# A change to a kernel

A Trainium2 kernel in Tile. Each change is traced through the code before it is run; then its result is given, and at the end why.

## The inputs

From the reference program:

~~~python
D_MODEL = 1024
BATCH = 1
SEQ = 4096
DEPTH = 1
MIX_WIDTH = D_MODEL
A_WIDTH = MIX_WIDTH // 2
A_HEADS = 4
A_HEAD_DIM = A_WIDTH // A_HEADS
CHUNK = 128
CONV_K = 5
B_WIDTH = MIX_WIDTH - A_WIDTH
B_HEAD_DIM = 64
B_Q_HEADS = B_WIDTH // B_HEAD_DIM
B_KV_HEADS = 2
Q_PER_KV = B_Q_HEADS // B_KV_HEADS
WINDOW = 128
BLOCK = 128
N_BUCKETS = 32
MAX_DISTANCE = 128
EPS = 1e-6
NEG_INF = -1e30
IN_COLS = (2 * A_WIDTH + A_WIDTH + A_WIDTH + A_WIDTH + 4 * A_HEADS
           + B_WIDTH + 2 * B_KV_HEADS * B_HEAD_DIM + B_WIDTH)
kernel_name = 'hybrid_mlstm_swa_parallel_heads'
_drawn_inputs = setup_inputs
def setup_inputs(seed: int = 0) -> dict:
    key = jax.random.key(seed)
    ks = jax.random.split(key, 12)
    f32 = jnp.float32
    x = jax.random.normal(ks[0], (BATCH, SEQ, D_MODEL), f32)
    norm_w = 1.0 + 0.02 * jax.random.normal(ks[1], (DEPTH, D_MODEL), f32)
    w_in = jax.random.normal(ks[2], (DEPTH, D_MODEL, IN_COLS), f32) * (D_MODEL ** -0.5)
    conv_w = jax.random.normal(ks[3], (DEPTH, CONV_K, 2 * A_WIDTH), f32) * (CONV_K ** -0.5)
    conv_b = 0.02 * jax.random.normal(ks[4], (DEPTH, 2 * A_WIDTH), f32)
    ig_b = 0.1 * jax.random.normal(ks[5], (DEPTH, 2 * A_HEADS), f32)
    fg_b = (jnp.tile(jnp.linspace(3.0, 6.0, A_HEADS, dtype=f32), 2)[None, :]
            + 0.1 * jax.random.normal(ks[6], (DEPTH, 2 * A_HEADS), f32))
    gate_b = jnp.concatenate([ig_b, fg_b], axis=-1)
    mhn_w = 1.0 + 0.02 * jax.random.normal(ks[7], (DEPTH, A_WIDTH), f32)
    sink = 0.5 * jax.random.normal(ks[8], (DEPTH, B_Q_HEADS), f32)
    rel_bias = 0.5 * jax.random.normal(ks[9], (N_BUCKETS, B_Q_HEADS), f32)
    w_out = jax.random.normal(ks[10], (DEPTH, MIX_WIDTH, D_MODEL), f32) * (MIX_WIDTH ** -0.5)
    final_norm_w = 1.0 + 0.02 * jax.random.normal(ks[11], (D_MODEL,), f32)
    return {'x': x, 'norm_w': norm_w, 'w_in': w_in, 'conv_w': conv_w, 'conv_b': conv_b,
            'gate_b': gate_b, 'mhn_w': mhn_w, 'sink': sink, 'rel_bias': rel_bias,
            'w_out': w_out, 'final_norm_w': final_norm_w}
def setup_inputs(seed=0):
    import zlib
    import numpy as np
    out = dict(_drawn_inputs(seed))
    spreads = {}
    factors = {'norm_w': 3.337,
     'conv_b': 46.183,
     'mhn_w': 23.536,
     'sink': 64.0,
     'rel_bias': 3.081,
     'final_norm_w': 8.004}
    for name, (base, spread) in spreads.items():
        noise = np.random.default_rng([zlib.crc32(name.encode()), seed]).standard_normal(out[name].shape)
        drawn = base * np.exp(spread * noise) if base else spread * noise
        out[name] = jnp.asarray(drawn.astype(out[name].dtype))
    for name, factor in factors.items():
        out[name] = (out[name] * factor).astype(out[name].dtype)
    return out
~~~

## The kernel

This version passes the check below. Parts that the changes do not touch are left out, as marked.

~~~python
import math
from contextlib import ExitStack
import numpy as np
import concourse.bass as bass
import concourse.tile as tile
from concourse import mybir
from concourse.masks import make_identity
F32 = mybir.dt.float32
F32R = mybir.dt.float32r
BF16 = mybir.dt.bfloat16
AF = mybir.ActivationFunctionType
ALU = mybir.AluOpType
PSUM = bass.MemoryType.PSUM
DRAM = bass.MemoryType.DRAM
S = 4096
D = 1024
KT = 8
NH = 4
NCH = 32
# ... lines 20 to 23 left out
def f32(ap):
    return ap.bitcast(F32)
class Ctx:
    pass
def setup(nc, tc, A, es):
    c = Ctx()
    c.nc, c.tc, c.A, c.es = nc, tc, A, es
    c.cp = es.enter_context(tc.tile_pool(name="const", bufs=1))
    c.wp = es.enter_context(tc.tile_pool(name="wgt", bufs=12))
    c.xp = es.enter_context(tc.tile_pool(name="xbuf", bufs=14))
    dp = es.enter_context(tc.tile_pool(name="dram", bufs=1, space=DRAM))
    pp = []
    nb = {"pj": 3, "a": 2, "b": 2, "c": 1}
    c.ps = lambda tag, shape, name: pp[-1].tile(shape, F32, tag=tag, bufs=c.nb[tag], name=name)
    c.nb = nb
    c.psum_es = None
    def psum(nb):
        if c.psum_es is not None:
            c.psum_es.close()
        c.psum_es = ExitStack()
        c.nb = nb
# ... lines 45 to 51 stand in the diff
    c.w_d = dp.tile([2, NCH, NH, 128], F32, name="w_d")
    c.q_d = dp.tile([NCH, 128, 512], F32, name="q_d")
    c.k_d = dp.tile([NCH, 128, 512], F32, name="k_d")
    c.kf_d = dp.tile([NCH, 128, 516], F32, name="kf_d")
    c.v_d = dp.tile([NCH, 128, 516], F32, name="v_d")
    c.cb_d = dp.tile([NCH, 128, 516], F32, name="cb_d")
    c.rs_d = dp.tile([16, 256], F32, name="rs_d")
# ... lines 59 to 66 stand in the diff
    c.nhalf = c.cp.tile([128, 4], F32, name="nhalf")
    nc.gpsimd.memset(c.nhalf, -0.5)
# ... lines 69 to 73 left out
def xtile(c, shape, dt, name):
    return c.xp.tile(shape, dt, tag="x4", name=name)
# ... lines 76 to 78 left out
    st = xtile(c, [128, nk, ncol], F32, name)
    c.nc.sync.dma_start(st, src)
    return st
def load_split(c, dst_h, dst_l, src, k0, nk, ncol, name, scales=None, st=None):
    nc = c.nc
    st = stage(c, src, nk, ncol, name) if st is None else st
# ... lines 85 to 91 left out
def behind(c, ins):
    return c.tc.issue_after(ins.ins) if ins is not None else ExitStack()
def cost(w, f):
    f.cost = w
    return f
# ... lines 97 to 109 left out
    for at, p in sorted(pieces, key=lambda z: z[0]):
# ... lines 111 to 117 left out
    wh, wl, xh, xl = ops
    nc.tensor.matmul(out, wl, xh, start=first, stop=False)
    nc.tensor.matmul(out, wh, xl, start=False, stop=False)
    nc.tensor.matmul(out, wh, xh, start=False, stop=last)
# ... lines 122 to 124 left out
def pass1(c):
    nc, tc, A = c.nc, c.tc, c.A
    NB = 16
    with ExitStack() as es:
        wk = es.enter_context(tc.tile_pool(name="p1", bufs=1, reuse_waits="tile"))
        x_in, LAST = {}, {}
# ... lines 131 to 149 left out
        def norm_both(b):
            norm_sq(b)
            ss, xs = SS.pop(b)
            with tc.high_priority(offset=EV):
                rstd = wk.tile([128, 2], F32, tag="rstd", bufs=2, name=f"rstd{b}")
                nc.vector.tensor_scalar(rstd, ss, 1.0 / D, EPS, ALU.mult, ALU.add)
                ins = nc.gpsimd.tensor_tensor(out=rstd, in0=rstd, in1=c.nhalf[:, 0:2], op=ALU.pow)
# ... lines 157 to 173 left out
        RAW, RSB = {}, {}
# ... lines 175 to 182 left out
        def load_raw(b, h):
            if b >= NB:
                return
            t = xtile(c, [128, 4, 256], F32, f"xraw{b}_{h}")
            LAST["raw"] = nc.sync.dma_start(t, A["xt"][b, :, 4 * h:4 * h + 4, :])
            RAW.setdefault(b, []).append(t)
        def norm_rows(b, after=None):
# ... lines 190 to 200 left out
        def spread(b):
# ... lines 202 to 204 left out
            with behind(c, LAST.get("at")):
                LAST["rsb"] = nc.sync.dma_start(RSB[b], c.rs_d[b].partition_broadcast(128))
        def scale_raw(b):
            with behind(c, LAST.get("pool")):
# ... lines 209 to 214 stand in the diff
                x = RAW[b][kk // 2][:, 2 * (kk % 2):2 * (kk % 2) + 2, :]
                xt = xtile(c, [128, 2, 2, 258], F32R, f"xT{b}_{kk}")
# ... lines 217 to 233 stand in the diff
        rbx = ohb[0:33, 1040:1168]
        nc.gpsimd.memset(rb[32:33, :], 1.0)
        nc.scalar.dma_start(oh, A["onehot"])
        nc.scalar.dma_start(rb[0:32, :], A["rel_bias"])
# ... lines 238 to 288 left out
        KK, Q, V, XT, ST = {}, {}, {}, {}, {}
# ... lines 290 to 301 left out
                st = wk.tile([128, 4], F32, tag="st", bufs=4, name=f"st{sl}")
# ... lines 303 to 329 left out
        PT, AB, OP = {}, {}, {}
# ... lines 331 to 355 left out
                AB[n] = wk.tile([128, 4, 128], F32, tag="ab", bufs=1, name=f"ab{n}")
# ... lines 357 to 379 left out
            def unit(kk):
                tp = c.ps("pj", [128, 2, 256], f"xtp{b}_{kk}")
                for k in range(2):
                    for i in range(2):
                        nc.tensor.transpose(tp[:, k, i * 128:(i + 1) * 128],
                                            xs[i][:, (2 * kk + k) * 128:(2 * kk + k + 1) * 128], c.ident)
                xt = xtile(c, [128, 2, 2, 258], F32R, f"xT{b}_{kk}")
                with tc.high_priority(offset=EV):
                    LAST["cast"] = nc.scalar.copy(xt[:, :, 0, 2:], tp)
                    nc.vector.tensor_tensor(out=xt[:, :, 1, 2:], in0=tp, in1=f32(xt[:, :, 0, 2:]), op=ALU.subtract)
                put(b, kk, xt)
# ... lines 391 to 394 left out
        def kproj(b):
            R = {}
# ... lines 397 to 421 left out
        def vproj(b):
            R = {}
# ... lines 424 to 427 left out
                    R[i] = c.ps("pj", [128, 2, 144], f"vp{n}")
# ... lines 429 to 451 left out
        def qproj(b):
            R = {}
            Q[b] = []
            def unit(m, k, j):
                if k == 0 and j == 0:
                    R["x"] = views(b)
                    R[m] = c.ps("pj", [128, 256], f"qp{b}_{m}")
                (xh, xl), qp = R["x"], R[m]
                w, x = ((1, xh), (0, xl), (0, xh))[j]
                nc.tensor.matmul(qp, wq[k // 2][:, k % 2, w, m * 128:m * 128 + 128], x[k],
                                 start=(k == 0 and j == 0), stop=(k == KT - 1 and j == 2))
                if k < KT - 1 or j < 2:
                    return
                qv = qp.rearrange("p (c q) -> p c q", c=4)
                qt = wk.tile([128, 4, 2, 64], F32R, tag="q", bufs=6, name=f"q{b}_{m}")
                with tc.high_priority(offset=EV):
                    for z in range(2):
                        a = slice(z * 64, z * 64 + 64)
                        o = slice(64 - z * 64, 128 - z * 64)
                        LAST["q"] = nc.scalar.activation(qt[a, :, z, :], qv[a], AF.Copy, scale=0.125)
                    for z in range(2):
                        a = slice(z * 64, z * 64 + 64)
                        o = slice(64 - z * 64, 128 - z * 64)
                        nc.vector.scalar_tensor_tensor(qt[o, :, z, :], qv[a], 0.125, f32(qt[a, :, z, :]),
                                                       ALU.mult, ALU.subtract)
                Q[b].append(qt)
# ... lines 478 to 497 left out
            def unit(n, k, j):
                if k == 0 and j == 0:
                    R[n] = c.ps("pj", [128, 512], f"v2p{n}")
                    if n % 2:
                        T[n // 2] = xtile(c, [128, 2, NH, 129], F32, f"v2t{n}")
                        nc.gpsimd.memset(T[n // 2][:, :, :, 128:129], 1.0)
                h, l = xview7(c, n, k)
                a, m = ((l, 0), (h, 1), (h, 0))[j]
                nc.tensor.matmul(R[n], a, c.w2[0][k // 2][:, k % 2, m, :], start=(k == 0 and j == 0),
                                 stop=(k == KT - 1 and j == 2))
                if k < KT - 1 or j < 2:
                    return
                t = c.v2[n] = T[n // 2][:, n % 2]
                nc.scalar.copy(t[:, :, 0:128], R[n].rearrange("p (h d) -> p h d", h=NH))
                nc.sync.dma_start(c.v_d[n], t.rearrange("p h d -> p (h d)"))
# ... lines 513 to 553 left out
        for b in range(NB - 3):
            if b:
                spread(b + 3)
            with behind(c, rsb3 if b == 1 else None):
                load_rows(b + 4)
            s1 = slot(4 * b + 1)
            A1 = slot(4 * b) + [lambda: norm_rows(b + 4, LAST["act"])]
            A1 += s1[:5] + [lambda: scale_raw(b + 3)] + s1[5:]
# ... lines 562 to 568 stand in the diff
        c.x7 = XT
        pieces = []
        for sl in range(4 * (NB - 3), 4 * NB):
            pieces += slot(sl)
        pieces += [(lambda i=i: att_o(2 * NCH - 1, i)) for i in range(3)]
        hooks = [(2 + 6 * i, lambda i=i: w2_piece(i)) for i in range(16)]
        hooks += [(p, lambda i=i: gate1(c, wk, i)) for i, p in enumerate((52, 54, 55, 57, 58, 60, 64))]
        hooks.sort(key=lambda h: h[0])
        hooks += [(100, lambda: gate2(c, wk)), (113, lambda: gate3(c, wk))]
        for p, f in hooks[::-1]:
            pieces.insert(p, f)
# ... lines 580 to 585 stand in the diff
    c.nc.vector.scalar_tensor_tensor(w[:, k % 2, 1, :], st, s, f32(w[:, k % 2, 0, :]), ALU.mult, ALU.subtract)
def xview7(c, n, k):
    t = c.x7[n // 2][k // 2]
    cs = slice(2 + (n % 2) * 128, 130 + (n % 2) * 128)
# ... lines 590 to 596 left out
        for t, nm in ((cw, "conv_w"), (cb, "conv_b")):
# ... lines 598 to 604 left out
        nc.scalar.activation(e, e, AF.Exp, scale=-1.0)
# ... lines 606 to 642 left out
    for out, src in ((cm[:, 0], a[:, 0]), (backwards(cm[:, 1]), backwards(a[:, 1]))):
        nc.vector.tensor_tensor_scan(out, src, src, -3.0e38, ALU.max, ALU.max)
    cl = c.cp.tile([128, 16], F32, name="cl")
    for i, src in enumerate((b[:, 0, 127:128], b[:, 1, 0:1], cm[:, 0, 127:128], cm[:, 1, 0:1])):
# ... lines 647 to 688 left out
    dp = c.ps("b", [128, 256], "dp")
# ... lines 690 to 723 left out
def load_xt(c, b, off, name, k):
    nc = c.nc
    t0 = b * 512
    lo = max(t0 - off, 0)
    z = lo - (t0 - off)
# ... lines 729 to 735 stand in the diff
    return bass.AP(tensor=t.tensor, offset=t.offset + n + 2 * g * NCH,
                   ap=[t.ap[0], [NCH, 2], [128 + NCH - 1 - 2 * n, 2]])
def pass2(c):
    nc, tc, A = c.nc, c.tc, c.A
    with ExitStack() as es:
        wk = es.enter_context(tc.tile_pool(name="p2", bufs=1, reuse_waits="tile"))
# ... lines 742 to 745 left out
        for j in range(4):
            wqs.append(wk.tile([128, 2, 512], F32, tag="kt", bufs=4, name=f"w2s2{j}"))
# ... lines 748 to 753 left out
        wk.tile([128, NH, 129], F32, tag="v", bufs=4, name="v2_")
        wk.tile([128, 2, 4, 128], F32R, tag="kt", bufs=4, name="kt_")
        C0 = wk.tile([128, NH, 129], F32, tag="C", bufs=2, name="C_init")
        nc.gpsimd.memset(C0, 0.0)
        CB, HL, XB = {NCH - 1: C0}, {}, {}
        VS, KTS, WV, KF, US = dict(c.v2), {}, {}, {}, {}
        def xv(b, k, lo, hi):
            if b < 7:
                return XB[b][k][:, 0, lo:hi], XB[b][k][:, 1, lo:hi]
# ... lines 763 to 795 stand in the diff
                if k == 0 and j == 0:
                    US["v", n] = c.ps("pj", [128, 512], f"v2p{n}")
                vp = US["v", n]
                h, l = xv(b, k, 2 + i * 128, 130 + i * 128)
                a, m = ((l, 0), (h, 1), (h, 0))[j]
                nc.tensor.matmul(vp, a, wv[k // 2][:, k % 2, m, :], start=(k == 0 and j == 0),
                                 stop=(k == KT - 1 and j == 2))
                if k < KT - 1 or j < 2:
                    return
                vt = wk.tile([128, NH, 129], F32, tag="v", bufs=4, name=f"v2_{n}")
                nc.gpsimd.memset(vt[:, :, 128:129], 1.0)
                nc.scalar.copy(vt[:, :, 0:128], vp.rearrange("p (h d) -> p h d", h=NH))
                nc.sync.dma_start(c.v_d[n], vt.rearrange("p h d -> p (h d)"))
                VS[n] = vt
            return [(lambda k=k, j=j: unit(k, j)) for k in range(KT) for j in range(3)]
        def qkproj(b, m):
# ... lines 812 to 815 left out
            R = {}
            def unit(lo, hi, k, j):
# ... lines 818 to 843 left out
                th = wk.tile([128, 512], F32, tag="th", bufs=1, name=f"th{b}_{m}")
                c.qth = nc.scalar.activation(th, acc, AF.Tanh)
                nc.vector.scalar_tensor_tensor(acc, th, 1.0, acc, ALU.add, ALU.mult)
                dst = c.k_d if m >= 4 else c.q_d
                nc.sync.dma_start(dst[4 * b:4 * b + 4, :, h * 128:h * 128 + 128].rearrange("n p t -> p n t"),
                                  acc.rearrange("p (n t) -> p n t", n=4))
                if m >= 4:
                    KTS[b, h] = acc
            return [[[(lambda z=z: unit(*z)) for z in [(lo, hi, k, j) for j in range(3)]] for k in range(KT)]
# ... lines 853 to 864 stand in the diff
            ps = [qkproj(7, m) for m in (1, 2, 3)]
            xb = lambda k: cost(0.0, lambda: XB.setdefault(6, []).append(load_xt(c, 6, 2, "xb", k)))
            out = [u for p in ps for u in flat(p[:-1])]
            out += [xb(k) for k in range(4)]
            for k in range(KT):
# ... lines 870 to 894 left out
        def kvmm(n, hh):
# ... lines 896 to 899 left out
                CB[n - 1] = wk.tile([128, NH, 129], F32, tag="C", bufs=2, name=f"C{n}")
                KF[n] = wk.tile([128, NH, 129], F32, tag="kf", bufs=2, name=f"kf{n}")
            Cn, kf = CB[n - 1], KF[n]
            kv = c.ps("ab"[hh % 2], [128, 2, 129], f"kv{n}_{hh}")
            kt, (wh, wl) = KTS[b, hh], WV[n]
            three_k(nc, kv, (kt[:, 0, i, :], kt[:, 1, i, :], wh[:, hh], wl[:, hh]), True, True)
            c.kfc = nc.scalar.copy(kf[:, hh, :], kv[:, 0, :])
            c.cst = nc.vector.scalar_tensor_tensor(
                Cn[:, hh, :], C[:, hh, :], c.decay[:, 1, hh, NCH - 1 - n:NCH - n], kv[:, 1, :],
                ALU.mult, ALU.add)
# ... lines 910 to 936 stand in the diff
                    gate4(c)
                    rnorm(c)
# ... lines 939 to 945 left out
            fill = flat(qkproj(b, 0))
            if b == 7:
                fill.append(cost(0.0, lambda: (gate5(c), weigh(n3))))
# ... lines 949 to 982 stand in the diff
    xT = c.XZ
    R, nxt = {}, []
    def unit(pr, k, i):
        if k == 0:
            R[i] = c.ps("pj", [128, 512], f"zbp{b}_{2 * pr + i}")
        ps = R[i]
        g = 2 * pr + i
        w = wb[k // 2][:, k % 2, :, g * 128:g * 128 + 128]
        three_k(nc, ps, (w[:, 0, :], w[:, 1, :], xT[k][:, 0, :], xT[k][:, 1, :]), k == 0, k == KT - 1)
        if pr and i and b < 7:
            nxt.append(load_xt(c, b + 1, 0, "xc", k))
            c.XZ = nxt
        if k < KT - 1:
            return
        t, at = tiles(f"{b}_{g}")
        nc.sync.dma_start(at, c.at_d[4 * b:4 * b + 4, :, g * 128:g * 128 + 128].rearrange("n p t -> p n t"))
        tv = t.rearrange("p n t -> p (n t)")
        nc.scalar.activation(tv, ps, AF.Tanh, scale=0.5)
        nc.vector.scalar_tensor_tensor(tv, tv, 1.0, ps, ALU.add, ALU.mult)
        nc.vector.tensor_mul(tv, tv, at.rearrange("p n t -> p (n t)"))
        nc.gpsimd.dma_start(c.y_d[4 * b:4 * b + 4, :, 4 + g, :].rearrange("n p t -> p n t"), t)
    if pairs:
        seq = [(pr, k, i) for pr in range(2) for k in range(KT) for i in range(2)]
    else:
        seq = [(pr, k, i) for pr in range(2) for i in range(2) for k in range(KT)]
    return [(lambda z=z: unit(*z)) for z in seq]
def pass3(c):
# ... lines 1010 to 1038 stand in the diff
            load_split(c, w[:, :, 0, :], w[:, :, 1, :], win_src(c, 2 * j, 2, 2560, 512), 2 * j, 2, 512, f"w3s{j}")
            c.w3.append(w)
        def decays(n):
# ... lines 1042 to 1044 left out
            for d in range(2):
# ... lines 1046 to 1048 left out
                with behind(c, TZ.get("t")):
                    for h in range(NH):
                        nc.scalar.activation(e[:, d, h, :], e[:, d, h, :], AF.Exp, bias=tmone(c, 0, d, h, n),
                                             scale=-1.0)
        def scores(n):
            L = Ls[n]
            e = L["e"]
            sp = c.ps("c", [128, NH, 128], f"S{n}")
            for h in range(NH):
                nc.tensor.matmul(sp[:, h, :], L["k"][:, h, :], L["q"][:, h, :], start=True, stop=True)
# ... lines 1059 to 1065 stand in the diff
        def weigh_q(n):
            if n >= NCH:
                return
# ... lines 1069 to 1075 stand in the diff
            num = NUM[n, h // 2]
            for d in range(2):
                out = num[:, i, d * 129:d * 129 + 129]
                nc.tensor.matmul(out, L["w"][:, d, h, :], C[:, h, d, :], start=True, stop=False)
# ... lines 1080 to 1085 left out
            hs = HS[n]
# ... lines 1087 to 1097 left out
            to, zs = OZ["o", n], OZ["z", n]
# ... lines 1099 to 1105 left out
            for h in range(NH):
                nc.vector.scalar_tensor_tensor(hs[:, h, :], hs[:, h, :], ss[:, h:h + 1], zs[:, h, :],
# ... lines 1108 to 1201 stand in the diff
            while n and stream:
                u = stream.pop(0)
# ... lines 1204 to 1246 stand in the diff
            interleave(fill, pieces)
    tail(c)
def out_prep(c, wk, t):
    nc, A = c.nc, c.A
    st = [xtile(c, [128, D], F32, f"wos{t}_{i}") for i in range(2)]
# ... lines 1252 to 1254 left out
        nc.scalar.activation(st[i], st[i], AF.Copy, scale=c.ws[:, t:t + 1] if i == 0 else 0.5)
# ... lines 1256 to 1264 left out
    for i, src in enumerate((b11, t2, b21, t1, t3)):
        out_split(c, wk, i, t, src)
def out_late(c, wk, t):
    st = xtile(c, [128, 2, 512], F32, f"wol{t}")
# ... lines 1269 to 1284 left out
        nc, A = c.nc, c.A
        self.c, self.wk, self.j = c, wk, j
# ... lines 1287 to 1304 left out
        c, wk, j = self.c, self.wk, self.j
# ... lines 1306 to 1317 left out
        nc, wk, j = self.c.nc, self.wk, self.j
# ... lines 1319 to 1331 left out
        src = (lambda: a11, lambda: self.s2, lambda: a12, lambda: self.s1, lambda: self.s[:, 0],
               lambda: self.s[:, 1], lambda: a22)[i]()
# ... lines 1334 to 1340 left out
        split = j == NCH // 2 - 1 and i == 6
        a, w = self.ops[i], c.w4[i]
        for lo, hi in ((0, 256), (256, 512)) if split else ((0, 512),):
            p = self.b[lo] = c.ps("pj", [128, 512], f"o{i}_{j}_{lo}")[:, 0:hi - lo]
# ... lines 1345 to 1352 left out
        nc, wk, j = self.c.nc, self.wk, self.j
# ... lines 1354 to 1357 left out
        def add(x, v):
            self.dve = nc.vector.tensor_add(x, p, v)
# ... lines 1360 to 1401 left out
    nc, tc, A = c.nc, c.tc, c.A
    c.psum({"pj": 8})
    with ExitStack() as es:
        wk = es.enter_context(tc.tile_pool(name="p4", bufs=1, reuse_waits="tile"))
        c.w4 = [[] for _ in range(7)]
        c.act = None
        c.ws = wk.tile([128, 4], F32, name="ws")
# ... lines 1409 to 1451 left out
        LAST = {}
# ... lines 1453 to 1476 left out
        after = OutPair(c, wk, 1)
# ... lines 1478 to 1502 left out
def body(nc, tc, A):
    with ExitStack() as es:
# ... lines 1505 to 1510 stand in the diff
            pass3(c)
            c.psum_es.close()
def host(x, norm_w, w_in, conv_w, conv_b, gate_b, mhn_w, sink, rel_bias, w_out, final_norm_w):
    a = lambda t: np.ascontiguousarray(np.asarray(t))
    w_in = a(w_in)[0]
# ... lines 1516 to 1541 left out
    arrays, A = {}, {}
    for name, a in host(**inputs).items():
        arrays[name] = a
        A[name] = nc.dram_tensor(name, a.shape, mybir.dt.from_np(a.dtype), kind="ExternalInput").ap()
# ... lines 1546 to 1550 left out
~~~

## The check

Each version is built for the chip and then run in the instruction-level simulator with its race detector on. The run must end, and the outputs must be finite and agree with the reference within bounds. A version can fail by a data race, a semaphore race, a deadlock, NaN or inf, wrong values, a read of memory that it has not written, or a refusal by the build. The simulator fills memory that was never written with NaN and refuses most reads of bytes that still belong to an earlier tile. Tile gives a tile its slot at its first write; tiles of one tag take their slots in the order in which the code first writes them, while other ready work may be reordered; a deadlock over slots is found when the kernel is built. The race detector takes semaphore waits and drains, with what follows from them, as order. Queue order serves between TensorE's matmuls and transposes, except in the row-tile case below; on another engine it does not order a compute instruction's write after an earlier compute instruction's read, whatever the distance. It also counts as data races, when nothing orders them, two engines on one PSUM bank and 32-partition quadrant, reads included; two matmuls from different row tiles of one tiling mode into one bank and quadrant; and two Pool instructions in which different Q7 cores both read or both write the same 16 partitions, the cores being counted from each operand's start partition. A wait on an engine's compute instruction covers its earlier compute instructions. Most reads of SBUF or PSUM bytes last written under another tensor's name are refused, padding included.

## Change 1, to the kernel above

~~~diff
--- before.py
+++ after.py
@@ -45,7 +45,7 @@
         pp.append(c.psum_es.enter_context(tc.tile_pool(name=f"psum{len(pp)}", bufs=1, space=PSUM, reuse_waits="tile")))
     c.psum = psum
     psum(nb)
-    c.xT_d = dp.tile([2, KT, 128, S], F32, name="xT_d")
+    c.xT_d = dp.tile([KT // 2, 128, 4, S], F32, name="xT_d")
     c.at_d = dp.tile([NCH, 128, 512], F32, name="at_d")
     c.bv_d = dp.tile([8, 32, 512], F32, name="bv_d")
     c.m_d = dp.tile([2, NCH, NH, 128], F32, name="m_d")
@@ -59,8 +59,9 @@
     c.r_d = dp.tile([NCH, 2, 4, 128], F32, name="r_d")
     c.bt_d = dp.tile([4, 128, 2, 512], F32, name="bt_d")
     c.y_d = dp.tile([NCH, 128, KT, 128], F32, name="y_d")
-    c.xo_d = dp.tile([NCH // 2, 7, 128, 512], F32, name="xo_d")
-    c.wt_d = dp.tile([7, 2, 128, 2, 512], F32, name="wt_d")
+    c.xo_d = dp.tile([NCH // 2, 4, 128, 4, 256], F32, name="xo_d")
+    c.x0_d = dp.tile([2, 2, 128, 4, 256], F32, name="x0_d")
+    c.wt_d = dp.tile([7, 2, 128, 2, 2, 512], F32, name="wt_d")
     c.ident = c.cp.tile([128, 128], F32, name="ident")
     make_identity(nc, c.ident)
     c.nw = c.cp.tile([128, KT], F32, name="nw")
@@ -209,6 +210,8 @@
                 for x in RAW[b]:
                     nc.gpsimd.tensor_tensor(out=x, in0=x, in1=RSB[b].unsqueeze(1).broadcast_to([128, 4, 256]),
                                             op=ALU.mult)
+                for h, x in enumerate(RAW[b]):
+                    nc.gpsimd.dma_start(c.xo_d[b, h], x)
         def splits(b):
             XT[b] = []
             def unit(kk):
@@ -217,17 +220,18 @@
                 nc.scalar.copy(xt[:, :, 0, 2:], x)
                 LAST["pool"] = nc.gpsimd.tensor_tensor(out=xt[:, :, 1, 2:], in0=x, in1=f32(xt[:, :, 0, 2:]), op=ALU.subtract)
                 put(b, kk, xt)
-                if kk % 2:
-                    load_raw(b + 1, kk // 2)
-            return [cost(0.0, lambda kk=kk: unit(kk)) for kk in range(4)]
+            def sums():
+                LAST["pool"] = block_sums(c, RAW[b])
+                for h, x in enumerate(RAW[b]):
+                    nc.gpsimd.dma_start(c.xo_d[b, 2 + h], x)
+                    load_raw(b + 1, h)
+            return [cost(0.0, lambda kk=kk: unit(kk)) for kk in range(4)] + [cost(0.0, sums)]
         def put(b, kk, xt):
             t0 = b * 256
             if b == NB - 2:
                 nc.vector.tensor_copy(xt[:, :, :, 0:2], f32(XT[b - 1][kk][:, :, :, 256:258]))
-            for z in range(2):
-                q = nc.sync if b < 3 else nc.gpsimd
-                q.dma_start(c.xT_d[z, 2 * kk:2 * kk + 2, :, t0:t0 + 256].rearrange("k p t -> p k t"),
-                            f32(xt[:, :, z, 2:]))
+            q = nc.sync if b < 3 else nc.gpsimd
+            q.dma_start(c.xT_d[kk, :, :, t0:t0 + 256], f32(xt[:, :, :, 2:]).rearrange("p k z t -> p (k z) t"))
             XT[b].append(xt)
         ohb = c.wp.tile([128, 1168], F32, tag="w8", name="ohb")
         oh, bsb, rb = ohb[0:33, 0:512], ohb[:, 512:1024], ohb[0:33, 1024:1032]
@@ -562,7 +566,7 @@
             A2 = slot(4 * b + 2) + slot(4 * b + 3)
             interleave(qproj(b + 1), A1)
             f2, tu = kproj(b + 2) + vproj(b + 2), splits(b + 3)
-            for p, u in zip((12, 20, 28, 36)[::-1], tu[::-1]):
+            for p, u in zip((8, 15, 22, 29, 33)[::-1], tu[::-1]):
                 f2.insert(p, u)
             interleave(f2, A2)
         w2_stage(0)
@@ -580,6 +584,13 @@
         fill = qproj(NB - 2) + kproj(NB - 1) + vproj(NB - 1) + qproj(NB - 1) + v2_units(range(31, 27, -1))
         interleave(fill, pieces)
         sinks()
+def block_sums(c, r):
+    nc = c.nc
+    (a, d), (b, e) = [(x[:, :, 0:128], x[:, :, 128:256]) for x in r]
+    nc.gpsimd.tensor_tensor(out=a, in0=a, in1=d, op=ALU.subtract)
+    nc.gpsimd.tensor_tensor(out=d, in0=d, in1=e, op=ALU.add)
+    nc.gpsimd.tensor_tensor(out=e, in0=e, in1=a, op=ALU.subtract)
+    return nc.gpsimd.tensor_tensor(out=b, in0=b, in1=e, op=ALU.subtract)
 def w2_split(c, w, st, k):
     s = c.nw[:, k:k + 1]
     c.nc.scalar.activation(w[:, k % 2, 0, :], st, AF.Copy, scale=s)
@@ -729,7 +740,7 @@
     t = xtile(c, [128, 2, 512 + off], F32R, f"{name}{b}_{k}")
     if z:
         nc.gpsimd.memset(f32(t[:, :, 0:z]), 0.0)
-    nc.sync.dma_start(f32(t[:, :, z:]), c.xT_d[:, k, :, lo:t0 + 512].rearrange("z p t -> p z t"))
+    nc.sync.dma_start(f32(t[:, :, z:]), c.xT_d[k // 2, :, 2 * (k % 2):2 * (k % 2) + 2, lo:t0 + 512])
     return t
 def tmpair(c, kind, n, g):
     t = c.TM[:, kind]
@@ -763,33 +774,67 @@
             i, lo, hi = (14, lo, hi) if hi <= 258 else (15, lo - 256, hi - 256)
             t = c.x7[i][k // 2][:, k % 2]
             return t[:, 0, lo:hi], t[:, 1, lo:hi]
-        def xunit(b, z):
-            i, kk = divmod(z, 4)
-            j = 2 * b + i
-            u = xtile(c, [128, 8, 128], F32, f"u{j}_{kk}")
-            add = lambda o, x, y, op: nc.gpsimd.tensor_tensor(out=o, in0=x, in1=y, op=op)
-            for k, sl in ((kk, slice(0, 8, 7)), (kk + 4, slice(2, 7, 4))):
-                h, l = [f32(v).rearrange("p (e t) -> p e t", e=2) for v in xv(b, k, 2 + 256 * i, 258 + 256 * i)]
-                add(u[:, sl, :], h, l, ALU.add)
-            add(u[:, 3], u[:, 7], u[:, 6], ALU.add)
-            add(u[:, 1], u[:, 3], u[:, 0], ALU.subtract)
-            add(u[:, 4], u[:, 0], u[:, 7], ALU.subtract)
-            add(u[:, 5], u[:, 2], u[:, 1], ALU.subtract)
-            nc.gpsimd.dma_start(c.xo_d[j, :, :, kk * 128:kk * 128 + 128].rearrange("i p t -> p i t"), u[:, 0:7])
+        def xunit(j):
+            r, h = [], {}
+            def load():
+                for i in range(2):
+                    r.append(xtile(c, [128, 4, 256], F32, f"u{j}_{i}"))
+                    for z in range(2):
+                        nc.sync.dma_start(r[i][:, 2 * z:2 * z + 2], c.xT_d[2 * i + z, :, 0:4:2, 256 * j:256 * j + 256])
+            def whole():
+                for i in range(2):
+                    for z in range(2):
+                        nc.gpsimd.dma_start(r[i][:, 2 * z:2 * z + 2], c.xT_d[2 * i + z, :, 1:4:2, 256 * j:256 * j + 256],
+                                            accum_op=ALU.add)
+            def keep(t):
+                for i in range(2):
+                    nc.gpsimd.dma_start(c.xo_d[j, t + i], r[i])
+            def sums():
+                block_sums(c, r)
+                if j:
+                    keep(2)
+            def high(i):
+                h[i] = xtile(c, [128, 4, 256], F32R, f"uh{i}")
+                nc.scalar.copy(h[i], r[i])
+                nc.gpsimd.dma_start(c.x0_d[i, 0], f32(h[i]))
+            def low(i):
+                nc.vector.tensor_tensor(out=r[i].bitcast(F32R), in0=r[i], in1=f32(h[i]), op=ALU.subtract)
+                nc.gpsimd.dma_start(c.x0_d[i, 1], r[i])
+            if j:
+                return [load, whole, lambda: keep(0), sums]
+            return [load, whole, sums] + [f for i in range(2) for f in (lambda i=i: high(i), lambda i=i: low(i))]
         def wunit(z):
             t, g = divmod(z, 4)
-            u = xtile(c, [128, 8, 128], F32, f"wu{t}_{g}")
-            add = lambda o, x, y, op: nc.gpsimd.tensor_tensor(out=o, in0=x, in1=y, op=op)
-            for k, sl in ((t, slice(0, 8, 7)), (t + 4, slice(2, 6, 3))):
-                src = A["w_in"][k * 128:k * 128 + 128, 1536:2560].rearrange("p (e f) -> p e f", e=2)
-                nc.sync.dma_start(u[:, sl, :], src[:, :, g * 128:g * 128 + 128])
-                nc.scalar.activation(u[:, sl, :], u[:, sl, :], AF.Copy, scale=c.nw[:, k:k + 1])
-            add(u[:, 3], u[:, 7], u[:, 0], ALU.subtract)
-            add(u[:, 1], u[:, 5], u[:, 3], ALU.subtract)
-            add(u[:, 4], u[:, 5], u[:, 7], ALU.subtract)
-            add(u[:, 6], u[:, 2], u[:, 1], ALU.subtract)
-            nc.gpsimd.dma_start(c.wt_d[:, t // 2, :, t % 2, g * 128:g * 128 + 128].rearrange("i p f -> p i f"), u[:, 0:7])
-        WU = list(range(16))
+            T = {}
+            def store(x, a):
+                nc.gpsimd.dma_start(c.wt_d[:, t // 2, :, t % 2, a, g * 128:g * 128 + 128].rearrange("i p f -> p i f"), x)
+            def load():
+                u = T["u"] = xtile(c, [128, 8, 128], F32, f"wu{t}_{g}")
+                for k, sl in ((t, slice(0, 8, 7)), (t + 4, slice(4, 6))):
+                    src = A["w_in"][k * 128:k * 128 + 128, 1536:2560].rearrange("p (e f) -> p e f", e=2)
+                    nc.sync.dma_start(u[:, sl, :], src[:, :, g * 128:g * 128 + 128])
+            def sums():
+                u = T["u"]
+                for k, sl in ((t, slice(0, 8, 7)), (t + 4, slice(4, 6))):
+                    nc.scalar.activation(u[:, sl, :], u[:, sl, :], AF.Copy, scale=c.nw[:, k:k + 1])
+                nc.vector.tensor_sub(u[:, 2], u[:, 7], u[:, 0])
+                nc.vector.tensor_sub(u[:, 1], u[:, 5], u[:, 2])
+                nc.vector.tensor_sub(u[:, 3], u[:, 5], u[:, 7])
+                nc.vector.tensor_sub(u[:, 6], u[:, 4], u[:, 1])
+                h = T["h"] = xtile(c, [128, 7, 128], F32R, f"wh{t}_{g}")
+                nc.scalar.copy(h, u[:, 0:7])
+                store(f32(h), 0)
+            def low():
+                u, h = T["u"], T["h"]
+                nc.vector.tensor_tensor(out=u[:, 0:7].bitcast(F32R), in0=u[:, 0:7], in1=f32(h), op=ALU.subtract)
+                store(u[:, 0:7], 1)
+            return [load, sums, low]
+        SIDE = [xunit(2), xunit(1), xunit(0)] + [wunit(z) for z in range(16)]
+        SIDE = [f for u in SIDE for f in u]
+        def side(k=1):
+            for _ in range(k):
+                if SIDE:
+                    SIDE.pop(0)()
         def vproj(n):
             b, i = n // 4, n % 4
             def unit(k, j):
@@ -853,12 +898,20 @@
                     for lo, hi in parts]
         def flat(parts):
             return [u for p in parts for k in p for u in k]
+        def seam(k):
+            op = lambda i: (lambda: c.ops0.setdefault(i, operand0(c, i)))
+            w = lambda i, j: (lambda: opweights(c, i, j))
+            ld = lambda nm: (lambda: load_scan(c, 0, (nm,)))
+            return ([op(1)], [op(2), w(4, 0)], [op(3)], [ld("e"), w(4, 1)], [ld("w")], [ld("cc"), w(5, 0)], [op(4)],
+                    [w(5, 1)])[k]
         def last_two(b):
             p2, p3 = qkproj(b, 2), qkproj(b, 3)
             out = flat(p2[:-1]) + flat(p3[:-1])
             for k in range(KT):
                 out += p2[-1][k] + p3[-1][k]
-                if b:
+                if b == 0:
+                    out += [cost(0.0, f) for f in seam(k)]
+                else:
                     out.append(cost(0.0, lambda k=k: XB.setdefault(b - 1, []).append(load_xt(c, b - 1, 2, "xb", k))))
             return out
         def last_three():
@@ -910,27 +963,25 @@
             if hh == NH - 1:
                 nc.gpsimd.dma_start(c.kf_d[n], kf.rearrange("p h d -> p (h d)"))
         for b in range(7, -1, -1):
-            XU = [lambda z=z, b=b: xunit(b, z) for z in range(8)]
-            def more(w):
-                if XU:
-                    XU.pop(0)()
-                if w and WU and 0 < b < 7:
-                    wunit(WU.pop(0))
             for pair in () if b == 7 else ((3, 2), (1, 0)):
                 vu = [vproj(4 * b + i) for i in pair]
                 for k in range(KT):
                     for u in vu[0][3 * k:3 * k + 3] + vu[1][3 * k:3 * k + 3]:
                         u()
-                more(False)
+                    if b and k % 2:
+                        side()
             if b == 0:
+                assert not SIDE
+                c.ops0 = {0: operand0(c, 0)}
                 for i in range(2):
                     for j in range(2):
                         opweights(c, i, j)
             for m in range(4, 8):
-                for u in flat(qkproj(b, m)):
+                us = flat(qkproj(b, m))
+                for i, u in enumerate(us):
                     u()
-                if b < 7:
-                    more(m % 2)
+                    if 0 < b < 7 and i % 12 == 11 and m < 7:
+                        side()
                 if b == 7 and m in (5, 6):
                     w2q((0, 1) if m == 5 else (2, 3))
                 if b == 7 and m == 6:
@@ -949,34 +1000,44 @@
             fill += last_three() if b == 7 else flat(qkproj(b, 1)) + last_two(b)
             at = [((8, 16, 28, 38)[h] / 96, lambda h=h, b=b: ktp(b, h)) for h in range(NH)]
             if b == 0:
-                def w1(i, j, late):
-                    with behind(c, c.kta if late == 0 else c.kfc), behind(c, c.ktv if late == 0 else c.cst):
-                        opweights(c, i, j)
-                at += [(37 / 96, lambda: [opweights(c, 2, j) for j in range(2)])]
-                at += [((39 + 8 * z) / 96, lambda z=z: w1(3, z, z)) for z in range(2)]
-                at += [((60 + 10 * z) / 96, lambda z=z: w1(4 + z // 2, z % 2, 1)) for z in range(3)]
+                at += [((4 + 8 * z) / 96, lambda z=z: opweights(c, 2 + z // 2, z % 2)) for z in range(4)]
             k0 = 44 if b == 7 else 34
             at += [((k0 + (96 - k0) * (4 * (n3 - n) + hh) / 16) / 96, lambda n=n, hh=hh: kvp(n, hh))
                    for n in range(n3, n3 - 4, -1) for hh in range(NH)]
-            if b == 7:
-                at += [((52 + 4 * z) / 96, lambda: more(False)) for z in range(8)]
-            else:
-                at += [(z / 96, lambda: more(True)) for z in (5, 20)]
             place(fill, at)
-            if b == 0:
-                opweights(c, 5, 1)
-                c.x0 = XB[0]
 def opweights(c, i, j, pool=None):
     nc = c.nc
     if pool is None:
         w = wtile(c, [128, 2, 2, 512], f"wt{i}_{j}")
     else:
         w = pool.tile([128, 2, 2, 512], F32R, tag="wx", bufs=2, name=f"wt{i}_{j}")
-    st = xtile(c, [128, 2, 512], F32, f"ws{i}_{j}")
-    nc.sync.dma_start(st, c.wt_d[i, j])
-    nc.scalar.copy(w[:, :, 0, :], st)
-    nc.vector.tensor_sub(w[:, :, 1, :], st, f32(w[:, :, 0, :]))
+    nc.sync.dma_start(f32(w), c.wt_d[WORD[i], j])
     c.wt[i].append(w)
+WORD = (0, 1, 2, 3, 5, 4, 6)
+OPT = ((0, 0), (3, 1), (2, 1), (2, 0), (3, 0), (1, 0), (1, 1))
+def operand0(c, i):
+    t = xtile(c, [128, 4, 2, 128], F32R, f"op{i}")
+    h, e = OPT[i]
+    for z in range(2):
+        if h < 2:
+            c.nc.sync.dma_start(f32(t[:, 2 * z:2 * z + 2]).rearrange("p k a t -> p (k a) t"),
+                                c.xT_d[2 * h + z, :, :, 128 * e:128 * e + 128])
+        else:
+            c.nc.sync.dma_start(f32(t[:, :, z, :]), c.x0_d[h - 2, z, :, :, 128 * e:128 * e + 128])
+    return t
+def load_scan(c, n, names):
+    r = c.Ls.setdefault(n, {})
+    for nm in names:
+        if n >= NCH:
+            continue
+        if nm == "cc":
+            t = r[nm] = xtile(c, [128, NH, 2, 129], F32, f"CC{n}")
+            c.nc.sync.dma_start(t[:, :, 1, :], c.cb_d[n].rearrange("p (h d) -> p h d", h=NH))
+            continue
+        e = r[nm] = xtile(c, [128, 2, NH, 128], F32, f"{nm.upper()}{n}")
+        for d in range(2):
+            m = (c.m_d if nm == "e" else c.w_d)[d, n if d == 0 else NCH - 1 - n].rearrange("h t -> (h t)")
+            c.nc.sync.dma_start(e[:, d].rearrange("p h t -> p (h t)"), m.partition_broadcast(128))
 def zunits(c, tiles, b, pairs=True):
     nc = c.nc
     wb = c.w3
@@ -1010,29 +1071,23 @@
     nc, tc, A = c.nc, c.tc, c.A
     with ExitStack() as es:
         wk = es.enter_context(tc.tile_pool(name="p3", bufs=1, reuse_waits="tile"))
-        c.psum({"pj": 2, "n": 2, "c": 1, "y": 1})
-        Ls, CCs, OZ, HS, NUM, OPS = {}, {}, {}, {}, {}, {}
+        c.psum({"pj": 3, "n": 2, "c": 1})
+        Ls, OZ, HS, NUM, OPS, RAW = c.Ls, {}, {}, {}, {}, {}
         TZ = {}
         def small(tag, bufs, name):
             return wk.tile([128, NH, 128], F32, tag=tag, bufs=bufs, name=name)
+        BUFS = {"k": 1, "q": 2, "kf": 1, "v": 2}
         def load(n, names):
-            r = Ls.setdefault(n, {})
             for nm in names:
                 if n >= NCH:
                     continue
-                if nm in "ew":
-                    e = r[nm] = xtile(c, [128, 2, NH, 128], F32, f"{nm.upper()}{n}")
-                    for d in range(2):
-                        m = (c.m_d if nm == "e" else c.w_d)[d, n if d == 0 else NCH - 1 - n].rearrange("h t -> (h t)")
-                        nc.sync.dma_start(e[:, d].rearrange("p h t -> p (h t)"), m.partition_broadcast(128))
-                    continue
-                if nm == "cc":
-                    t = CCs[n] = xtile(c, [128, NH, 2, 129], F32, f"CC{n}")
-                    nc.sync.dma_start(t[:, :, 1, :], c.cb_d[n].rearrange("p (h d) -> p h d", h=NH))
+                if nm not in BUFS:
+                    load_scan(c, n, (nm,))
                     continue
                 d = {"q": c.q_d, "k": c.k_d, "kf": c.kf_d, "v": c.v_d}[nm]
                 w = 129 if nm in ("kf", "v") else 128
-                t = r[nm] = wk.tile([128, NH, w], F32, tag="l" + nm, bufs=2 if nm == "v" else 1, name=f"l{nm}{n}")
+                t = wk.tile([128, NH, w], F32, tag="l" + nm, bufs=BUFS[nm], name=f"l{nm}{n}")
+                Ls.setdefault(n, {})[nm] = t
                 TZ[nm, n] = nc.sync.dma_start(t.rearrange("p h d -> p (h d)"), d[n])
         def zweights(j):
             w = wtile(c, [128, 2, 2, 512], f"w3_{j}")
@@ -1059,7 +1114,7 @@
             for d in range(2):
                 c.em = nc.vector.tensor_mul(e[:, d], sp, e[:, d])
         def state(n):
-            CN, CC = CCs[n + 1], CCs[n]
+            CN, CC = Ls[n + 1]["cc"], Ls[n]["cc"]
             for h in range(NH):
                 nc.vector.scalar_tensor_tensor(CN[:, h, 0, :], CC[:, h, 0, :], c.decay[:, 0, h, n:n + 1],
                                                Ls[n]["kf"][:, h, :], ALU.mult, ALU.add)
@@ -1069,7 +1124,7 @@
             w, q = Ls[n]["w"], Ls[n]["q"]
             nc.vector.tensor_tensor(out=w, in0=w, in1=q.unsqueeze(1).broadcast_to([128, 2, NH, 128]), op=ALU.mult)
         def heads(n, h):
-            L, C = Ls[n], CCs[n]
+            L, C = Ls[n], Ls[n]["cc"]
             i = h % 2
             if i == 0:
                 NUM[n, h // 2] = c.ps("n", [128, 2, 512], f"num{n}_{h}")
@@ -1108,94 +1163,106 @@
                                                ALU.mult, ALU.mult)
         def yout(n):
             hs = HS.pop(n)
-            yp = c.ps("y", [128, NH, 128], f"yp{n}")
+            yp = c.ps("c", [128, NH, 128], f"yp{n}")
             for h in range(NH):
                 nc.tensor.transpose(yp[:, h, :], hs[:, h, :], c.ident)
-            ya = small("th", 1, f"ya{n}")
+            ya = small("ya", 1, f"ya{n}")
             nc.scalar.copy(ya, yp)
             nc.gpsimd.dma_start(c.y_d[n][:, 0:4, :], ya)
-        def op_load(g):
-            j, i = divmod(g, 7)
-            if j >= NCH // 2 or (j == 0 and i in (0, 2)):
+        def raw(j, t):
+            if j >= NCH // 2:
                 return
-            t = OPS[g] = small("xr", 2, f"xr{j}_{i}")
-            nc.sync.dma_start(t.rearrange("p k t -> p (k t)"), c.xo_d[j, i])
-        def op_split(g):
-            if g not in OPS:
+            x = RAW[j, t] = xtile(c, [128, 4, 256], F32, f"r{j}_{t}")
+            if t:
+                nc.sync.dma_start(x, c.xo_d[j, t])
+            else:
+                nc.sync.dma_start(x[:, :, 0:128], c.xo_d[j, 0, :, :, 0:128])
+        def split(j, i):
+            if i == 7:
+                j, i = j + 1, 0
+            if j >= NCH // 2:
                 return
-            st = OPS[g]
-            t = OPS[g] = xtile(c, [128, 2, 4, 128], F32R, f"op{g}")
-            nc.scalar.copy(t[:, 0], st)
-            (nc.gpsimd if g % 7 % 2 else nc.vector).tensor_tensor(out=t[:, 1], in0=st, in1=f32(t[:, 0]),
-                                                                   op=ALU.subtract)
-        def operand(g, z, k):
-            if g in (0, 2):
-                return c.x0[k + 2 * g][:, z, 2:130]
-            return OPS[g][:, z, k, :]
+            if j == 0:
+                if i > 4:
+                    c.ops0[i] = operand0(c, i)
+                OPS[0, i] = c.ops0[i]
+                return
+            t, e = OPT[i]
+            x = RAW[j, t][:, :, 128 * e:128 * e + 128]
+            op = OPS[j, i] = xtile(c, [128, 4, 2, 128], F32R, f"op{j}_{i}")
+            nc.scalar.copy(op[:, :, 0, :], x)
+            (nc.gpsimd if i % 2 else nc.vector).tensor_tensor(out=op[:, :, 1, :], in0=x, in1=f32(op[:, :, 0, :]),
+                                                              op=ALU.subtract)
         def pair(j):
-            P, T = {}, {}
+            P = {}
             n = 2 * j
+            f = lambda t: t.rearrange("p h d -> p (h d)")
+            def new(nm, m):
+                t = OZ[nm, m] = small("oz", 6, f"{nm}{m}")
+                return f(t)
+            def silu(m):
+                z = OZ["z", m]
+                th = small("th", 1, f"th{m}")
+                TZ["t"] = nc.scalar.activation(th, z, AF.Tanh, scale=0.5)
+                nc.vector.scalar_tensor_tensor(z, th, 1.0, z, ALU.add, ALU.mult)
             def evict(i):
-                p = P[i]
-                f = lambda t: t.rearrange("p h d -> p (h d)")
-                def silu(m):
-                    z = OZ["z", m]
-                    th = small("th", 1, f"th{m}")
-                    TZ["t"] = nc.scalar.activation(th, z, AF.Tanh, scale=0.5)
-                    nc.vector.scalar_tensor_tensor(z, th, 1.0, z, ALU.add, ALU.mult)
+                p = P.pop(i)
+                get = lambda nm, m: f(OZ[nm, m])
+                add = nc.vector.tensor_add
                 with tc.high_priority(offset=EV):
                     if i == 0:
-                        OZ["z", n] = small("z", 3, f"z{n}")
+                        nc.scalar.copy(new("o", n), p)
                     elif i == 1:
-                        T["u"] = small("u", 1, f"u{j}")
+                        add(new("o", n + 1), p, get("o", n))
+                    elif i == 2:
+                        add(new("z", n), p, get("o", n + 1))
+                    elif i == 3:
+                        add(new("z", n + 1), p, get("z", n))
+                        add(get("o", n + 1), p, get("o", n + 1))
                     elif i == 4:
-                        OZ["z", n + 1] = small("z", 3, f"z{n + 1}")
-                    elif i in (2, 6):
-                        o = OZ["o", n + i // 4] = small("o", 2, f"o{n + i // 4}")
-                    z, u = f(OZ["z", n]), f(T["u"]) if i else None
-                    if i == 0:
-                        nc.scalar.copy(z, p)
-                    elif i == 4:
-                        nc.vector.tensor_add(f(OZ["z", n + 1]), p, z)
-                        nc.vector.tensor_add(u, p, u)
+                        add(get("z", n), p, get("z", n))
                     else:
-                        dst, src = {1: (u, z), 2: (f(o) if i == 2 else 0, z), 3: (z, u), 5: (z, z),
-                                    6: (f(o) if i == 6 else 0, u)}[i]
-                        nc.vector.tensor_add(dst, p, src)
-                    if i in (2, 6):
+                        o = get("o", n + i - 5)
+                        add(o, p, o)
                         TZ["t"] = nc.scalar.activation(o, o, AF.Tanh, scale=0.5)
-                if i in (4, 5):
-                    silu(n + (5 - i))
+                if i in (3, 4):
+                    silu(n + 4 - i)
             def mm(i, k, a):
-                g = 7 * j + i
                 if k == 0 and a == 0:
                     P[i] = c.ps("pj", [128, 512], f"P{j}_{i}")
                 z, m = ((1, 0), (0, 1), (0, 0))[a]
-                nc.tensor.matmul(P[i], operand(g, z, k), c.wt[i][k // 2][:, k % 2, m, :],
+                nc.tensor.matmul(P[i], OPS[j, i][:, k, z, :], c.wt[i][k // 2][:, k % 2, m, :],
                                  start=k == 0 and a == 0, stop=k == 3 and a == 2)
                 if k == 3 and a == 2:
                     evict(i)
+            def ahead(i):
+                split(j, i + 1)
+                if i == 2 and j:
+                    raw(j, 1)
+                elif i == 3:
+                    raw(j + 1, 0)
+                elif i == 5:
+                    raw(j + 1, 3)
+                elif i == 6:
+                    raw(j + 1, 2)
             out = []
             for i in range(7):
-                g = 7 * j + i
-                out.append(cost(0.0, lambda g=g: op_load(g + 3)))
                 us = [(lambda z=(i, k, a): mm(*z)) for k in range(4) for a in range(3)]
-                us.insert(4, cost(0.0, lambda g=g: op_split(g + 1)))
+                us.insert(4, cost(0.0, lambda i=i: ahead(i)))
                 out += us
             return out
-        load(0, ("k", "q"))
-        for nm, b in (("u", 1), ("o", 2), ("z", 3), ("th", 1), ("hs", 2)):
-            small(nm, b, nm)
-        op_load(1)
-        load(0, ("e", "w", "cc", "v", "kf"))
-        nc.gpsimd.memset(CCs[0][:, :, 0, :], 0.0)
         for j in range(2):
             opweights(c, 6, j, wk)
+        for nm, b in (("oz", 6), ("lk", 1), ("lq", 2)):
+            small(nm, b, nm)
+        load(0, ("k", "v", "kf", "q"))
+        nc.gpsimd.memset(Ls[0]["cc"][:, :, 0, :], 0.0)
         TZ["t"] = c.qth
         with behind(c, TZ["q", 0]):
             load(1, ("e", "w", "cc"))
         decays(0)
         weigh_q(0)
+        OPS[0, 0] = c.ops0[0]
         stream = [u for j in range(NCH // 2) for u in pair(j)]
         def take(n):
             out = []
@@ -1204,43 +1271,42 @@
                 n -= getattr(u, "cost", 1.0) > 0
                 out.append(u)
             return out
-        for u in take(72):
+        for u in take(60):
             u()
-        load(1, ("v",))
-        load(2, ("e", "cc"))
+        load(1, ("v", "q"))
         scores(0)
-        load(1, ("q", "k"))
+        load(1, ("k",))
         with behind(c, c.em):
             state(0)
             load(1, ("kf",))
             weigh_q(1)
         def ztiles(nm):
-            return [small(g, b, g + nm) for g, b in (("o", 2), ("z", 3))]
+            return [small("oz", 6, f"{g}z{nm}") for g in "ab"]
         zs = []
         for n in range(NCH):
             m = n + 1
-            load(n + 2, ("w", "v"))
-            load(n + 3, ("e", "cc"))
+            load(n + 2, ("cc", "e", "w", "q"))
             if n + 2 < NCH:
                 state(m)
             load(n + 2, ("kf",))
             fill = take(42)
             if n == NCH - 2:
-                c.XZ = [load_xt(c, 0, 0, "xc", k) for k in range(KT)]
+                c.XZ = xz = []
                 zs = zunits(c, ztiles, 0)
-                fill, zs = fill + zs[:30], zs[30:]
+                fill += [cost(0.0, lambda k=k: xz.append(load_xt(c, 0, 0, "xc", k))) for k in range(KT)] + zs[:12]
+                zs = zs[12:]
             if m == NCH:
                 fill = zs
             pieces = [lambda: decays(m), lambda: None]
             pieces += [(lambda h=h: heads(n, h)) for h in range(NH)]
-            pieces.append(lambda: weigh_q(m) if m > 1 else None)
+            pieces.append(lambda: (load(n + 2, ("v",)), weigh_q(m) if m > 1 else None))
             if n:
                 pieces.append(lambda: yout(n - 1))
             if m < NCH:
-                pieces.append(lambda: (scores(m), load(n + 2, ("q", "k"))))
+                pieces.append(lambda: (scores(m), load(n + 2, ("k",))))
+                pieces.append(lambda: None)
             else:
-                pieces += [lambda: yout(n)]
-            pieces.append(lambda: None)
+                pieces += [lambda: None] * 6 + [lambda: yout(n)] + [lambda: None] * 2
             if n == NCH - 3:
                 for i in range(4):
                     pieces.insert(3 * i + 1, lambda i=i: zweights(i))
@@ -1505,6 +1571,7 @@
         c = setup(nc, tc, A, es)
         c.w3, c.w4, c.XR = [], [], {}
         c.wt = [[] for _ in range(7)]
+        c.Ls = {}
         with tc.manual_schedule(engines={mybir.EngineType.PE}):
             pass1(c)
             pass2(c)
~~~

### Trace

1. The diff, hunk by hunk.
 - `xT_d` becomes [4,128,4,S], its third axis being (k z). `xo_d` becomes [16,4,128,4,256]. `x0_d` is new. `wt_d` gains a hi/lo axis.
 - `scale_raw` stores RAW to `xo_d[b,0:2]`.
 - `splits` gains `sums`, which stores `xo_d[b,2:4]` and then calls `load_raw(b+1)`. `put` becomes one DMA.
 - `block_sums` is four Pool subtractions or additions in place.
 - `load_xt` reads the new layout.
 - `xunit` and `wunit` become lists of steps popped from `SIDE`. `xunit` uses an accumulating DMA.
 - `seam` loads operands, weights and scan tiles during the last projection.
 - `opweights` becomes a plain DMA permuted by `WORD`. `operand0`, `load_scan` and `OPT` are new.
 - pass3: PSUM is pj 3, n 2, c 1. The tag `oz` has 6 slots. `raw`, `split` and `evict` are rewritten, the loads are reordered, and `XZ` is filled lazily.

2. Layout of `xT_d`. `put` writes `c.xT_d[kk, :, :, t0:t0 + 256]` from "p (k z) t", so index 2k+z. `load_xt` reads `2*(k%2):2*(k%2)+2` of block k//2: k=5 gives block 2, indices 2 and 3, hi then lo. `xunit` takes `0:4:2` (hi of both k) and adds `1:4:2` (lo). `operand0` reads all four indices into `t[:, 2z:2z+2]`, viewed as (k a). All agree.

3. Who writes `xo_d`? `scale_raw(b + 3)` for b=0..12 covers blocks 3..15. `xunit(2)` and `xunit(1)` cover 2 and 1. Block 0 is read through `operand0` only: halves 0 and 1 from `xT_d`, sums from `x0_d`. `raw(j, t)` runs only for j from 1 up. With t=0 it loads only `0:128`, and `OPT` uses (0,0) alone of that tile. No unwritten byte is read here.

4. Do the in-place sums keep the algebra? With a=A11, d=A21, b=A12, e=A22:
 - `a=a-d` gives S3; `d=d+e` gives S1 from the old e.
 - `e=e-a` gives A22-A11+A21 = S2; `b=b-e` gives S4.
 - So tile 2 is [S3|S1] and tile 3 is [S4|S2]. `OPT` therefore reads A11, S2, S1, S3, S4, A12, A22.

5. Weights. `u[0]`=B11, `u[7]`=B12, `u[4]`=B21, `u[5]`=B22. Then u2=B12-B11=T1, u1=B22-T1=T2, u3=B22-B12=T3, u6=B21-T2. `WORD` gives the seven products B11, T2, T1, T3, B22, B21, u6, matching `OPT` in turn. All of `u[:, 0:7]` is written before `nc.scalar.copy(h, u[:, 0:7])`. The 16 (t,g) pairs fill `wt_d[:, t//2, :, t%2, a, g*128..]`, and `opweights` reads [128,2,2,512] in that same order.

6. Evictions.
 - o_n=P1; o_{n+1}=P1+S2T2.
 - z_n=o_{n+1}+S1T1; z_{n+1}=z_n+S3T3, which is C22.
 - o_{n+1} gains S3T3; z_n gains S4B22 (C12); o_n gains A12B21 (C11); o_{n+1} gains A22·u6 (C21).
 - `silu(n + 4 - i)` hits n+1 at i=3 and n at i=4, both after the z is complete.

7. Is o_n complete before `heads(n)` reads it? After `take(60)`, product 5 ends 12 units into the 42 of n=0. `heads(0,3)` is piece 6 of 9, past the middle. At n=30 the fill has 24+12 units, and product 5 ends at 12 of 36, while heads 3 is piece 6 of 10. The body of `interleave` is left out, but even spreading puts the eviction first.

8. PSUM: pj 3 banks, n 2 tiles of [2,512] fp32 = 4 banks, c 1, so 8. `yp` now shares `c` with `S`. PE order is `yout(n-1)` then `scores(m)`. `yp` is released by `nc.scalar.copy(ya, yp)` and `S` by the DVE multiply, neither of which needs a later matmul. No cycle.

9. Tag `oz`, six slots. Pair 0 takes o0,o1,z0,z1, then o2,o3; z2 and z3 come during n=1. At worst z3 waits for o1, freed by `heads(1)`. Until then PE can hold P3 and P4 in two of three pj banks, and heads(1) is issued well before the third is exhausted. At n=31 two `at`/`t` pairs plus o31 and z31 make six.

10. Tag `x4`, 14 slots, pass3. For even n at the loads: e,w,cc of three chunks 9, OPS5, raw(j,1), raw(j+1,0): 12; after `ahead(5)` 14. For odd n: 9, OPS1, OPS2, raw3, raw2: 13; `ahead(2)` adds OPS3 and raw1 after OPS1 is freed: 14. Releases of the scan and operand tiles depend on earlier PE work. At n=30, six scan tiles plus eight `xc` make 14.

11. Tag `w8`, 12 slots, b=0. Products 0 and 1 follow `vproj`; 2 and 3 follow the key projection. `seam` loads at k=1,3,5,7, each just after a query weight pair is finished with. The `f32(w)` DMA brings values already produced as F32R by `wunit`.

12. Is `SIDE` empty at b=0? Length 4+4+7+48=63. `vproj` pops 2·4·6=48. The projections m=4..6 for b=6..1 pop at least 2·3·6=36, given 24 or more units each. The assert holds. The accumulating DMA is on the gpsimd queue, which the Trainium skill says is the one path allowed; it warns that an accumulate must wait for the earlier DMA on those bytes. `load` writes the same tile `r[i]`, so Tile tracks that order, and `sums` follows likewise.

13. Pool write-after-read in `block_sums`: `d` is overwritten after the first instruction read it. Operands cover all 128 partitions from 0, so each core keeps its own 16. Tile records the WAR on the same tile. The stores of RAW before `sums` are on the same tracked tile too.

14. The early `ld("cc")` reads `cb_d[0]` in pass2. Is it stored before? The load follows k=5 of `last_two`, at unit 48+36=84 of 96 if each projection has one part. `kvp(0,0)` stands at 34+62·12/16=80.5, and CB[0] is finished by `kvp(1,3)` at 76.6. The store of `cb_d` and the body of `kvp` are left out; a store with n=0, hh=0 precedes the load. `m_d` and `w_d` come from the b=7 gates.

15. Forecast: no printed line leads to a failure. The riskiest new access is the early read of `cb_d[0]`, closed as far as printed lines reach by the placement 80.5 before 84. Next is slot pressure in `x4`, where the counted maximum is 14 of 14. A pass is expected.

Verdict before the run: it passes the check (chance of passing: 77 in 100).

### Result

The version passed the check. It also gave the right result on a Trainium2 chip.

## Why change 1 passed

A near version deadlocked:

~~~text
DeadlockException: Deadlock detected!
Tile xc0_7_18751 (needed by I-18752, InstDMACopy from kernel.py::743) is waiting for a slot of tag 'x4' of pool 'xbuf' (bufs=14); all of that tag's slots are held by CC30_18375, CC31_18541, E30_18377, E31_18543, W30_18380, W31_18546, r15_1_18599, xc0_0_18737, xc0_1_18739, xc0_2_18741, xc0_3_18743, xc0_4_18745, xc0_5_18747, xc0_6_18749.
If the tiles on a line above must be live at the same time, raise bufs= for their tag or give some of them another tag.
  line 1613, in kernel: with tile.TileContext(nc, schedule_with_timeline_sim=True) as tc:
~~~

From that version to this one:

~~~diff
--- before.py
+++ after.py
@@ -1292,7 +1292,8 @@
             fill = take(42)
             if n == NCH - 2:
-                c.XZ = [load_xt(c, 0, 0, "xc", k) for k in range(KT)]
+                c.XZ = xz = []
                 zs = zunits(c, ztiles, 0)
-                fill, zs = fill + zs[:12], zs[12:]
+                fill += [cost(0.0, lambda k=k: xz.append(load_xt(c, 0, 0, "xc", k))) for k in range(KT)] + zs[:12]
+                zs = zs[12:]
             if m == NCH:
                 fill = zs
~~~

The tightest place is the tag `x4`, 14 slots, at n=30. Six scan tiles (CC, E and W of chunks 30 and 31) are live, and eight `xc` tiles are wanted: exactly 14. While all six scan tiles are live, nothing else may hold a slot when the eighth is first written.

By then 60+42·30=1320 of 16·84=1344 units are taken, so products 5 and 6 of pair 15 remain. `ahead(5)`, inside product 5, calls `split(15, 6)`, the last reader of `r15_1` and first writer of `op15_6`, also in `x4`.

The near version called `load_xt` eight times before that fill was emitted. Its message lists the six scan tiles, `r15_1` and `xc0_0` to `xc0_6`, which is 14, with `xc0_7` waiting. First writes of a tag go in code order (a given rule), so `op15_6` queues behind `xc0_7`, and the split that would free `r15_1` cannot run. Product 6 then cannot run either; likely the chunk-30 `heads` behind it on PE, which would free scan tiles, are stuck too.

Here the loads are zero-cost closures appended to `fill`, after the 24 product units and before `zs[:12]`. `op15_6` is therefore written first and `r15_1` released. `c.XZ = xz` is the list that `zunits` binds, filled before its units read it.

The trace in hindsight. Step 10 decided the slot question. Its "six scan tiles plus eight `xc` make 14" is right, but it never asked where the loads stand relative to `split(15, 6)`, the ordering on which the case turns; step 15 ranked `cb_d[0]` first instead.

Step 9 is false at "At worst z3 waits for o1": six slots hold o0, o1, z0, z1, o2, o3, and chunk 0 returns two, o0 and z0, enough for z2 and z3.

Steps 7, 11 and 14 rested on left-out lines (`interleave`, `wtile`, the part counts, `kvp` and the `cb_d` store). The result settles those doubts for this version: slots suffice, and the early `cb_d[0]` read passes the race detector. The chip run gave the right result.

To carry over. When loads that fill a tag to its last slot are issued ahead of queued work, check whether that queued work still has to write a tile of the same tag or make the last read of one that holds a slot.
